# A change to a kernel

A Trainium2 kernel in Tile. Each change is traced through the code before it is run; then its result is given, and at the end why.

## The inputs

From the reference program:

~~~python
D_MODEL = 1024
BATCH = 1
SEQ = 1024
DEPTH = 1
DEC_BATCH = 8
DEC_SEQ = 8
PAST_LEN = 2048
PAGE_SIZE = 128
SSM_WIDTH = D_MODEL // 2
SSM_GROUP = 16
SSM_GROUPS = SSM_WIDTH // SSM_GROUP
SSM_STATE = 64
DT_MIN = 0.001
DT_MAX = 0.1
N_HEADS = 8
Q_LORA = 384
KV_LORA = 256
QK_NOPE = 64
QK_ROPE = 32
QK_HEAD = QK_NOPE + QK_ROPE
V_HEAD = 64
ROPE_THETA = 10000.0
ATTN_SCALE = QK_HEAD ** -0.5
Q_BLOCK = 128
D_FF = ((8 * D_MODEL // 3 + 255) // 256) * 256
PLE_DIM = 256
EPS = 1e-6
SPLIT_POINTS = (SSM_WIDTH,
                SSM_WIDTH + Q_LORA,
                SSM_WIDTH + Q_LORA + KV_LORA,
                SSM_WIDTH + Q_LORA + KV_LORA + QK_ROPE,
                SSM_WIDTH + Q_LORA + KV_LORA + QK_ROPE + D_MODEL)
D_IN = SPLIT_POINTS[-1] + D_MODEL
kernel_name = 'hybrid_s5_mla_decoder_step'
_first_inputs = setup_inputs
_narrow_inputs = setup_inputs
~~~

The reference program's inputs, by name, type and shape:

~~~text
x_prompt: float32 [1, 1024, 1024]
x_sample: float32 [8, 8, 1024]
p_prompt: float32 [1, 1, 1024, 256]
p_sample: float32 [1, 8, 8, 256]
cache_ckv: float32 [1, 160, 128, 256]
cache_kpe: float32 [1, 160, 128, 32]
state_ssm_re: float32 [1, 8, 32, 64]
state_ssm_im: float32 [1, 8, 32, 64]
page_table: int32 [8, 16]
norm_attn_g: float32 [1, 1024]
w_in: float32 [1, 1024, 3232]
q_norm_g: float32 [1, 384]
w_uq: float32 [1, 384, 8, 96]
kv_norm_g: float32 [1, 256]
w_uk: float32 [1, 256, 8, 64]
w_uv: float32 [1, 256, 8, 64]
q_norm_nope_g: float32 [1, 64]
q_norm_rope_g: float32 [1, 16]
k_norm_nope_g: float32 [1, 64]
k_norm_rope_g: float32 [1, 16]
ssm_lam_re: float32 [1, 32, 64]
ssm_lam_im: float32 [1, 32, 64]
ssm_log_dt: float32 [1, 32]
ssm_b_re: float32 [1, 32, 64, 16]
ssm_b_im: float32 [1, 32, 64, 16]
ssm_c_re: float32 [1, 32, 16, 64]
ssm_c_im: float32 [1, 32, 16, 64]
ssm_d: float32 [1, 512]
w_glu: float32 [1, 512, 512]
w_branch_a: float32 [1, 512, 1024]
w_branch_b: float32 [1, 512, 1024]
w_out: float32 [1, 1024, 1024]
norm_ffn_g: float32 [1, 1024]
w_gate: float32 [1, 1024, 2816]
w_up: float32 [1, 1024, 2816]
w_down: float32 [1, 2816, 1024]
norm_ple_g: float32 [1, 1024]
w_ple_gate: float32 [1, 1024, 1024]
w_ple: float32 [1, 256, 1024]
~~~

## The kernel

This version passes the check below. Parts that the changes do not touch are left out, as marked.

~~~python
import math
from collections import deque
from contextlib import ExitStack
import numpy as np
import concourse.bass as bass
import concourse.tile as tile
from concourse import mybir
from concourse._compat import with_exitstack
F32 = mybir.dt.float32
F32R = mybir.dt.float32r
I32 = mybir.dt.int32
AF = mybir.ActivationFunctionType
# ... lines 13 to 15 left out
DRAM = bass.MemoryType.DRAM
# ... lines 17 to 20 left out
NT = SEQ + NS
CH = ((0, 368), (368, 728), (728, 1088))
# ... lines 23 to 30 left out
FT = 22
FBLK = (4, 4, 4, 4, 3, 3)
# ... lines 33 to 38 left out
WRB = 2
# ... lines 40 to 58 left out
QKORD = (7, 6, 5, 4, 2, 3, 1, 0)
PTN = 4
NYP = (1, 2, 2)
ORD = 'stp'
PPG = 4
PPY = 24
LY = (1, 2)
LV = 2
PSL = 2
# ... lines 68 to 73 stand in the diff
        self.total = 0
        self.tags = {}
        self.live = {}
        self.n = 0
        self.grow(pool, n)
    def get(self, shape, dt=F32, name="t"):
        if not self.q:
            raise RuntimeError("arena full: " + " ".join(sorted(self.live.values())))
        tag = self.q.popleft()
        self.n += 1
        nm = f"{name}_{self.n}"
        t = tag[0].tile(list(shape), dt, name=nm, tag=tag[1])
        self.tags[id(t)] = (tag, t)
        self.live[id(t)] = name
        return t
    def free(self, *ts):
        for t in ts:
            if isinstance(t, (list, tuple)):
                self.free(*t)
                continue
            tag, _ = self.tags.pop(id(t))
            del self.live[id(t)]
            self.q.append(tag)
# ... lines 97 to 103 left out
def body(ctx, tc, I, O):
    nc = tc.nc
    V, A, G, PE, SP = nc.vector, nc.scalar, nc.gpsimd, nc.tensor, nc.sync
    ctx.enter_context(tc.manual_schedule())
    cp = ctx.enter_context(tc.tile_pool(name="const", bufs=1))
    wp = ctx.enter_context(tc.tile_pool(name="wp", bufs=2))
    dr = ctx.enter_context(tc.tile_pool(name="dram", bufs=1, space=DRAM))
    cnt = [0]
    def T(pool, shape, dt=F32, name="c", tag=None, **k):
        cnt[0] += 1
        nm = f"{name}{cnt[0]}"
        return pool.tile(list(shape), dt, name=nm, tag=tag or nm, **k)
    cst = T(cp, list(I["cst"].shape), name="cst")
# ... lines 117 to 133 left out
    gt = T(cp, list(I["gains"].shape), name="gains")
    SP.dma_start(gt, I["gains"])
    g_attn, g_ffn, g_ple = gt[:, 0:8], gt[:, 8:16], gt[:, 16:24]
    g_qn, g_kvn = gt[:, 24:27], gt[:, 27:29]
    g_qrope, g_krope, g_qnope, g_knope = (gt[:, 31 + i:32 + i] for i in range(4))
    g_k96 = gt[0:96, 29:30]
    ssm_d = gt[:, 35:39]
    Rt = T(cp, [128, NTT], name="Rt")
    fin = T(cp, [128, 32, 9], name="fin")
# ... lines 143 to 158 stand in the diff
            h = T(wp, [128, 8, 128], F32R, "wh", tag="wh")
            l = T(wp, [128, 8, 128], F32R, "wl", tag="wl")
            A.activation(h, r, AF.Copy)
            V.tensor_tensor(l, r, f(h), op=ALU.subtract)
            his[u], los[u] = h, l
            nxt["split"] = u + 1
            w_load()
    def w_block():
        b = nxt["blk"]
# ... lines 168 to 174 stand in the diff
        nxt["blk"] = -(-nxt["blk"] // 8) * 8
        w = w_block()
        u = nxt["blk"] // 8
        nxt["blk"] += 7
        return his[u].rearrange("p b c -> p (b c)"), los[u].rearrange("p b c -> p (b c)")
    side = []
    def spawn(gen, wait=0):
        side.append([gen, wait])
    def tick(n=1):
        for s in list(side):
            s[1] -= n
            if s[1] <= 0:
                try:
                    s[1] = next(s[0]) or 1
                except StopIteration:
                    side.remove(s)
    def drain():
        while side:
            tick(1000)
    sb = ctx.enter_context(tc.tile_pool(name="sb", bufs=1))
    S = Arena(sb, N_SLOTS)
    def split(hi, lo, x, g=None, leng=None):
        if g is None:
            A.activation(hi, x, AF.Copy)
            (leng or V).tensor_tensor(lo, x, f(hi), op=ALU.subtract)
        else:
            A.activation(hi, x, AF.Copy, scale=g)
            V.scalar_tensor_tensor(lo, x, g, f(hi), op0=ALU.mult, op1=ALU.subtract)
    def mm3(ps, xh, xl, first, last, w=None, chunks=CH, tk=True):
        wh, wl = w or w_block()
        for j, (a, b) in enumerate(((wh, xh), (wh, xl), (wl, xh))):
            for c, (c0, c1) in enumerate(chunks):
                PE.matmul(ps[c][:, :c1 - c0], a, b[:, c0:c1], start=first and j == 0, stop=last and j == 2)
        if tk:
            tick()
    def rsqrt(out, x, n, t1, t2):
        V.tensor_scalar(t1, x, 1.0 / n, EPS, op0=ALU.mult, op1=ALU.add)
        V.tensor_scalar(out.bitcast(I32), t1.bitcast(I32), -0.5, 1597463007.0, op0=ALU.mult, op1=ALU.add)
        for _ in range(3):
# ... lines 214 to 216 left out
    def rsqrt_pool(out, x, n, t1, t2):
        G.tensor_scalar(t1, x, 1.0 / n, EPS, op0=ALU.mult, op1=ALU.add)
        V.tensor_scalar(out.bitcast(I32), t1.bitcast(I32), -0.5, 1597463007.0, op0=ALU.mult, op1=ALU.add)
        for _ in range(3):
# ... lines 221 to 224 left out
    def small(shape, dt=F32):
        return T(cp, shape, dt, "sm", tag="sm%d" % int(np.prod(shape[1:])), bufs=2 if np.prod(shape[1:]) > 200 else 4)
    def token_sums(x, k, ind, n, y=1):
        h = S.get([k, NT], F32R, "sh")
        l = S.get([k, NT], F32R, "sl")
        A.activation(h, x, AF.Copy)
        V.tensor_tensor(l, x, f(h), op=ALU.subtract)
# ... lines 232 to 234 left out
        for t in range(NTT):
            for j, z in enumerate((h, l)):
                PE.matmul(p[:, t * n:t * n + n], z[:, TOK[t]:TOK[t] + 128], ind, start=j == 0, stop=j == 1)
        S.free(h, l)
        return p[:, :NTT * n].rearrange("p (t n) -> p t n", n=n)
    def run(gen):
        try:
            while True:
                next(gen)
        except StopIteration as e:
            return e.value
    def row_bcast(psget, cols, out):
        for t0, t1 in ((0, 4), (4, 8), (8, 9)):
            p = psget()
            for t in range(t0, t1):
                PE.transpose(p[:, (t - t0) * 128:(t - t0 + 1) * 128], cols[:, t:t + 1].to_broadcast([128, 128]), ident)
            if t0 < 8:
                A.activation(out[:, t0 * 128:t1 * 128], p, AF.Copy)
            else:
                A.activation(out[:, 1024:1088], p[:, 64:128], AF.Copy)
    def stats(acc, n, out, rb, y=(1, 1, 2)):
        V.tensor_tensor(acc[0], acc[0], acc[1], op=ALU.add)
        S.free(acc[1])
        yield y[0]
        p = yield from token_sums(acc[0], 128, onesr[:, 0:2], 2, y[1])
# ... lines 260 to 262 left out
    def sum_squares(k, x, acc):
        if k < 2:
            A.activation(acc[k], x, AF.Square)
        else:
            s = S.get([128, NT], name="sq")
            A.activation(s, x, AF.Square)
            (V if k % 2 == 0 else G).tensor_tensor(acc[k % 2], acc[k % 2], s, op=ALU.add)
            S.free(s)
    gaS = T(dr, [8, 128, NT], name="gaS")
    gbS = T(dr, [8, 128, NT], name="gbS")
    maS = T(dr, [8, 128, NT], name="maS")
    uS = T(dr, [4, 128, NT], name="uS")
    yS = T(dr, [4, 8, 16, 8, NCHK], name="yS")
    zS = T(dr, [4, 128, NT], name="zS")
    boS = T(dr, [4, 128, NT], name="boS")
    pM = ctx.enter_context(tc.tile_pool(name="psM", bufs=1, space=PSUM))
    psA = tc.tile_pool(name="psA", bufs=1, space=PSUM)
    pA = psA.__enter__()
    mi = [0]
    def d3():
        return [T(pA, [128, 512], F32, "d", tag="d", bufs=6) for _ in range(3)]
# ... lines 284 to 291 left out
    A.activation(warm, warm, AF.Copy)
    xh, xl = [], []
    acc = [S.get([128, NT], name="acc") for _ in range(2)]
    xs = []
    for k in range(8):
        x = S.get([128, NT], name="x")
        SP.dma_start(x, I["xT"][k])
# ... lines 299 to 301 left out
    SP.dma_start(cst, I["cst"])
    spA = S.get([128, 96 + 512], name="spA")
    SP.dma_start(spA, I["spA"])
    Bab = S.get([128, 2, 32, 16], name="Bab")
    SP.dma_start(Bab, I["Bab"])
    ps2 = [d3(), d3()]
    uraw = []
    def u_raw(m):
        t = S.get([128, NT], name="ur")
        for c, (c0, c1) in enumerate(CH):
            A.activation(t[:, c0:c1], ps2[m][c][:, :c1 - c0], AF.Copy)
        uraw.append(t)
    for k in range(8 + ULAG):
        if k < 8:
            h = S.get([128, NT], F32R, "xh")
            l = S.get([128, NT], F32R, "xl")
            if k == 1:
                w_split()
            split(h, l, xs[k], g_attn[:, k:k + 1])
            if k == 0:
                w_split()
            sum_squares(k, xs[k], acc)
            xh.append(h)
            xl.append(l)
            S.free(xs[k])
        for m, kk in ((0, k), (1, k - ULAG)):
            if 0 <= kk < 8:
                mm3(ps2[m], xh[kk], xl[kk], kk == 0, kk == 7, w=(his[m][:, kk], los[m][:, kk]), tk=False)
        if k == 7:
            for r, x in ((onesr, ones), (ind8r, ind8), (roper, ropeind)):
                A.activation(r, x, AF.Copy)
            Rb = S.get([128, NT], name="Rb")
            st_gen = stats(acc, 1024, Rt, Rb, AY)
            next(st_gen)
            u_raw(0)
            w_split()
            next(st_gen)
    u_raw(1)
    nxt["blk"] = 16
    spawn(st_gen, AY[0])
    def mtile(evac):
        ps = d3()
        for k in range(8):
            mm3(ps, xh[k], xl[k], k == 0, k == 7)
        evac(ps)
    def ev_gate(m, dst):
        def ev(ps):
            t = S.get([128, NT], name="gt")
            for c, (c0, c1) in enumerate(CH):
                V.tensor_tensor(t[:, c0:c1], ps[c][:, :c1 - c0], Rb[:, c0:c1], op=ALU.mult)
            o = S.get([128, NT], name="go")
            A.activation(o, t, AF.Sigmoid)
            G.dma_start(dst[m], o)
            S.free(t, o)
        return ev
    def u_store(m, src):
        t = S.get([128, 8, NCHK], name="u")
        for c, (c0, c1) in enumerate(CH):
            V.tensor_tensor(t[:, :, c0 // 8:c1 // 8].rearrange("p s j -> p j s"),
                            src[c].rearrange("p (j s) -> p j s", s=8),
                            Rb[:, c0:c1].rearrange("p (j s) -> p j s", s=8), op=ALU.mult)
        G.dma_start(uS[m].rearrange("p (s j) -> p s j", s=8), t)
        S.free(t)
    def ev_u(m):
        def ev(ps):
            if m == 2:
                for i in range(2):
                    u_store(i, [uraw[i][:, c0:c1] for c0, c1 in CH])
                    S.free(uraw[i])
            u_store(m, [ps[c][:, :c1 - c0] for c, (c0, c1) in enumerate(CH)])
        return ev
    Cab = S.get([128, 2, 32, 16], name="Cab")
    SP.dma_start(Cab, I["Cab"])
    SM = {}
    def ssm_tables():
        lamr, lami, ldt = spA[:, 0:32], spA[:, 32:64], spA[:, 64:96]
        tn = [0]
        tp = [S.get([128, 32, 32], name="tiny") for _ in range(2)]
# ... lines 380 to 388 left out
        def frac(p):
            k = tiny()
            V.tensor_scalar(k, p, MAGIC, MAGIC, op0=ALU.add, op1=ALU.subtract)
            return tt(p, k, ALU.subtract)
        def fine_exp(out, x, sh):
            b = [S.get(sh, name="fe") for _ in range(4)]
# ... lines 395 to 398 left out
            V.tensor_scalar(k, k, MAGIC, None, op0=ALU.subtract)
# ... lines 400 to 417 left out
        thl = tt(th, thh, ALU.subtract)
# ... lines 419 to 422 left out
        def ts(a, c):
# ... lines 424 to 426 left out
        s1 = frac(ts(thh, I1))
        s2 = frac(ts(thl, I1))
        s3 = frac(ts(thh, I2))
        rest = tt(ts(thl, I2), ts(thh, I3), ALU.add)
        tot = tt(tt(tt(s1, s2, ALU.add), s3, ALU.add), rest, ALU.add)
        t1h = tiny()
        V.tensor_scalar(t1h, tot, 3072.0, 3072.0, op0=ALU.add, op1=ALU.subtract)
        t1l = tt(tt(tt(tt(s1, t1h, ALU.subtract), s2, ALU.add), s3, ALU.add), rest, ALU.add)
        b3 = [128, 32, 33]
        jb = jmul[:, None, :].to_broadcast(b3)
        ph = S.get(b3, name="ph")
        kk = S.get(b3, name="kk")
        st = S.get(b3, name="st")
        ct = S.get(b3, name="ct")
        yield 1
        def wrap():
            V.tensor_scalar(kk, ph, MAGIC, MAGIC, op0=ALU.add, op1=ALU.subtract)
            V.tensor_tensor(ph, ph, kk, op=ALU.subtract)
        G.tensor_tensor(ph, jb, t1h[:, :, None].to_broadcast(b3), op=ALU.mult)
# ... lines 446 to 450 left out
        V.tensor_tensor(ph, ph, kk2, op=ALU.add)
# ... lines 452 to 454 left out
        V.tensor_scalar(ph2, ph, 0.25, None, op0=ALU.add)
        V.tensor_scalar(kk2, ph2, MAGIC, MAGIC, op0=ALU.add, op1=ALU.subtract)
        G.tensor_tensor(ph2, ph2, kk2, op=ALU.subtract)
        yield 2
        A.activation(st, ph, AF.Sin, scale=TWO_PI)
        A.activation(ct, ph2, AF.Sin, scale=TWO_PI)
# ... lines 461 to 472 left out
        V.tensor_scalar(Prs, Pr, sgn, None, op0=ALU.mult)
        V.tensor_scalar(Pin, Pi, -1.0, None, op0=ALU.mult)
        V.tensor_scalar(PiS, Pi, nsgn, None, op0=ALU.mult)
# ... lines 476 to 485 left out
        V.tensor_scalar(f2, fi, nsgn, None, op0=ALU.mult)
# ... lines 487 to 489 left out
        BB = S.get([128, 2, 32, 16], name="BB")
# ... lines 491 to 499 left out
        SM.update(st=st, ct=ct, pw=pw, pw2=pw2, BB=BB, Pr=Pr, Pi=Pi, Prs=Prs, Pin=Pin, PiS=PiS, pm=pm)
    def ssm_block(q):
        g0 = 8 * q
        gs = slice(g0, g0 + 8)
        Pr, Prs, Pin, PiS, pm, BB, st, ct = (SM[k] for k in ("Pr", "Prs", "Pin", "PiS", "pm", "BB", "st", "ct"))
# ... lines 505 to 519 left out
        by = [128, 8, 8, 16]
        G.tensor_tensor(Y, BB[:, 0, gs, None, :].to_broadcast(by), Pr[:, gs, 0:8, None].to_broadcast(by), op=ALU.mult)
        V.tensor_tensor(Y2, BB[:, 1, gs, None, :].to_broadcast(by), PiS[:, gs, 0:8, None].to_broadcast(by), op=ALU.mult)
        V.tensor_tensor(Y, Y, Y2, op=ALU.add)
# ... lines 524 to 555 left out
        G.tensor_tensor(Tc, Ac, Bc, op=ALU.mult)
        V.tensor_tensor(t1, As, Bs, op=ALU.mult)
        V.tensor_tensor(Tc, Tc, t1, op=ALU.subtract)
        G.tensor_tensor(Ts, As, Bc, op=ALU.mult)
        V.tensor_tensor(t2, Ac, Bs, op=ALU.mult)
        V.tensor_tensor(Ts, Ts, t2, op=ALU.add)
# ... lines 562 to 583 left out
        V.tensor_tensor(t1, t1, t2, op=ALU.add)
# ... lines 585 to 600 left out
        V.tensor_tensor(e1, e1, e2, op=ALU.add)
# ... lines 602 to 652 left out
        for c, (c0, c1) in enumerate(CH):
# ... lines 654 to 668 left out
        for c, (c0, c1) in enumerate(CH):
# ... lines 670 to 684 left out
        V.tensor_tensor(r2, Rt, Rt, op=ALU.mult)
        V.tensor_tensor(r2, r2, pq[:, :, 0], op=ALU.mult)
        rsqrt(F1, r2, 384, small([128, NTT]), small([128, NTT]))
        V.tensor_tensor(F1, F1, Rt, op=ALU.mult)
        V.tensor_tensor(F2, F1, F1, op=ALU.mult)
# ... lines 690 to 721 left out
    def k_rotary():
# ... lines 723 to 728 left out
        V.tensor_tensor(r, x, cs[0], op=ALU.mult)
        G.tensor_tensor(sw, sw, cs[1], op=ALU.mult)
        yield 2
        V.tensor_tensor(r, r, sw, op=ALU.add)
# ... lines 733 to 736 left out
        hx = S.get([8, 512], name="hexp")
# ... lines 738 to 741 left out
        A.activation(x, r, AF.Copy, scale=g_krope[0:48])
# ... lines 743 to 758 left out
    drain()
# ... lines 760 to 767 left out
        ps = d3()
        for c, (c0, c1) in enumerate(CH):
# ... lines 770 to 772 left out
        for c, (c0, c1) in enumerate(CH):
            A.activation(row[:, c0:c1], ps[c][:8, :c1 - c0], AF.Copy)
        S.free([x[0] for x in sqs])
# ... lines 776 to 784 left out
    def sq_split(x, ind):
        k = x.shape[0]
        hl = [S.get([k, NT], F32R, "sq") for _ in range(2)]
# ... lines 788 to 792 left out
        ps = d3()
# ... lines 794 to 797 left out
        for c, (c0, c1) in enumerate(CH):
# ... lines 799 to 829 left out
        split(h, l, x, leng=G)
# ... lines 831 to 839 left out
        A.activation(Qh, q, AF.Copy, scale=g_qnope)
# ... lines 841 to 843 left out
        V.scalar_tensor_tensor(Ql, q, g_qnope, f(Qh), op0=ALU.mult, op1=ALU.subtract)
# ... lines 845 to 849 left out
        G.tensor_tensor(Kl, kk, f(Kh), op=ALU.subtract)
# ... lines 851 to 856 left out
        for hh_, ts in ((2 * m + 1, odd), (2 * m, even)):
# ... lines 858 to 907 left out
        ps = d3()
# ... lines 909 to 912 left out
        for c, (c0, c1) in enumerate(CH):
# ... lines 914 to 931 left out
    G.tensor_scalar(rq, rq, SCALE, 1.0, op0=ALU.mult, op1=ALU.mult)
# ... lines 933 to 935 left out
    psC = tc.tile_pool(name="psC", bufs=1, space=PSUM, reuse_waits="tile")
# ... lines 937 to 939 left out
    def p_set(j):
        P = [S.get([128, 1024], name="P") for _ in range(4)]
# ... lines 942 to 963 left out
    def qk(h, i):
# ... lines 965 to 968 left out
        for c0 in range(0, n, 512):
# ... lines 970 to 976 left out
        for _ in range(QKLAG):
            yield
        P = Pt[h % 2][i]
# ... lines 980 to 983 left out
    def pv(h, g, kt):
        last = 4 * g + 3
# ... lines 986 to 988 left out
        c0 = max(kt - 4 * g, 0) * 128
# ... lines 990 to 996 left out
        hl = ptb[ptn[0] % PTN]
        ptn[0] += 1
        split(hl[:, 0, c0:], hl[:, 1, c0:], p[:, c0:])
        for _ in range(PVLAG):
# ... lines 1001 to 1039 left out
        for _ in range(len(active)):
# ... lines 1041 to 1061 left out
    def d_prep():
# ... lines 1063 to 1077 left out
        for k in range(2):
# ... lines 1079 to 1083 left out
            A.activation(qtil[:, k].rearrange("p b h q -> p h b q"), p.rearrange("p (h b q) -> p h b q", h=8, b=8), AF.Copy)
        S.free(wT)
        wuA = S.get([128, 2, 2, 256], F32R, name="wuA")
        split(wuA[:, :, 0], wuA[:, :, 1], wuk[:, :, 0:256])
        yield 1
        WB = [S.get([128, 2, 384], F32R, "WB") for _ in range(2)]
        for k in range(2):
            split(WB[k][:, 0, 64:320], WB[k][:, 1, 64:320], wuk[:, k, 256:512])
# ... lines 1092 to 1098 left out
        G.tensor_tensor(qrs[32:64], qf, f(qrs)[0:32], op=ALU.subtract)
# ... lines 1100 to 1102 left out
        DP.update(wuA=wuA, WB=WB, qtil=qtil, qrs=qrs, knew=knew)
        yield DPW[2]
        DP.update(olat=S.get([128, 2, NH, NB, NQ], name="olat"), sqt=S.get([128, 2, 2, 256], name="sqd"))
# ... lines 1106 to 1119 left out
    def chain(b, q=1):
        s, ms, kss, _ = st_.pop(b)
# ... lines 1122 to 1132 left out
        PE.transpose(p[0:64, 0:128], mx, ident)
# ... lines 1134 to 1137 left out
        PE.transpose(p[:, 0:64], m2.to_broadcast([64, 128]), ident[0:64, 0:64])
        V.tensor_tensor(s, s, p[:, None, 0:64].to_broadcast([128, NBLK, 64]), op=ALU.subtract)
# ... lines 1140 to 1142 left out
        PP = []
        def weights(j):
            PP.append(S.get([128, 8, 128], F32R, "PP"))
            split(PP[j][:, :, 0:64], PP[j][:, :, 64:128], s[:, 8 * j:8 * j + 8], leng=G)
        weights(0)
        pn = ppn[b % 2]
        split(pn[:, 0:64], pn[:, 64:128], s[:, 16])
# ... lines 1150 to 1155 left out
        def pv(i):
            if i < NPAGE:
                st, mv = PP[i // 8][:, i % 8], nat[i // 2][:, :, i % 2]
            else:
                st, mv = pn, cnat.rearrange("p j k c -> p j (k c)")
            for j in range(2):
                PE.matmul(o[:, 0:256], st, mv[:, j], start=i == 0 and j == 0, stop=i == NBLK - 1 and j == 1)
        for g in range(8 + NLAG):
            if g < 8:
                n = S.get([128, 2, 2, 256], F32R, "nat")
                x = rawN[4 * b + g // 2][:, 2 * (g % 2):2 * (g % 2) + 2]
                split(n[:, 0], n[:, 1], x, leng=V if q > 1 and g % LV else G)
                nat.append(n)
                if g % 2:
                    S.free(rawN.pop(4 * b + g // 2))
# ... lines 1171 to 1183 left out
        PE.matmul(p[:, 0:1], sm.rearrange("p a c -> p (a c)"), ones[:, 0:1], start=True, stop=True)
# ... lines 1185 to 1187 left out
        A.activation(ob, o[:, 0:256], AF.Copy, scale=rs)
        yield CW[7] * q
        p = m1("mA") if b >= NB - 2 else T(pD, [128, 512], F32, "c", tag="c", bufs=1)
        for k in range(2):
            PE.matmul(p[:, k * 64:(k + 1) * 64], ob[:, k * 128:(k + 1) * 128], fold, start=True, stop=True)
        A.activation(DP["olat"][:, :, :, b, :], p[:, 0:128].rearrange("p (k h q) -> p k h q", k=2, h=8), AF.Copy)
    def pair_split(g):
# ... lines 1195 to 1197 left out
        ra = rawT.pop(g)
        t = S.get([128, 2, 2, 256], F32R, "T")
        split(t[:, 0], t[:, 1], ra[:, :, 0:256])
        if i == 0:
            s = S.get([128, NBLK, 64], name="s")
            sk = small([128, 64])
            SP.dma_start(sk, I["smask"][:, 64 * b:64 * b + 64])
            st_[b] = (s, small([128, NPAGE, 8]), small([128, NPAGE]), sk)
            cs = slice(320 * (b % 2), 320 * (b % 2) + 64)
            for k in range(2):
                w = DP["WB"][k]
                split(w[:, 0, cs], w[:, 1, cs], DP["qtil"][:, k, b].rearrange("p h q -> p (h q)"))
# ... lines 1210 to 1212 left out
        A.activation(ks, kr, AF.Copy)
        V.tensor_tensor(ks[64:128], kr[64:128], f(ks)[64:128], op=ALU.subtract)
        kq = T(cp, [128, 2, 32], name="kq", tag="kq", bufs=2)
# ... lines 1216 to 1219 left out
    for h in range(-1, NH):
        if h == NH - 2:
            spawn(d_prep(), DPW[0])
# ... lines 1223 to 1225 left out
        if h < 0:
            drain()
            S.free(ch, cl)
            p_set(1)
            ptb.extend(S.get([128, 2, 512], F32R, "pt") for _ in range(PTN))
        if h + 1 < NH:
            S.free(HT[h + 1])
        if h < 5 and h % 2:
            spawn(pair_prep((h + 1) // 2 + 1), 1)
    while active:
        step()
    drain()
    S.free(Vt, Pa[1], Px, ptb)
    psC.__exit__(None, None, None)
    psD = tc.tile_pool(name="psD", bufs=1, space=PSUM, reuse_waits="tile")
    pD = psD.__enter__()
    def score(b, th, tl, kk, pa=None):
        p = T(pD, [128, 512], F32, "b", tag="b", bufs=3)
        wc = slice(64 * (b % 2), 64 * (b % 2) + 320)
        wq = slice(320 * (b % 2), 320 * (b % 2) + 64)
        qc = slice(256 * (b % 2), 256 * (b % 2) + 64)
        for k in range(2):
            for j, (a, w) in enumerate(((th, 0), (th, 1), (tl, 0))):
                first = k == 0 and j == 0
                st = a[:, k * 128:(k + 1) * 128]
                if pa is not None:
                    PE.matmul(pa, st, wuA[:, k, w], start=first, stop=k == 1 and j == 2)
                    PE.matmul(p[:, 0:320], st, WB[k][:, w, wc], start=first, stop=False)
                else:
                    PE.matmul(p[:, qc], st, WB[k][:, w, wq], start=first, stop=False)
        PE.matmul(p[:, qc], kk, qrs[:, b], start=False, stop=True)
        return p[:, qc], p[:, 64 - 64 * (b % 2):320 - 64 * (b % 2)]
    pas = {}
    def page(n):
        b, i = divmod(n, NPAGE)
        s, ms, _, sk = st_[b]
        t, ks = tts[n // 2], kss_[n // 4]
        if n % 2 == 0:
            pas[0] = T(pD, [128, 512], F32, "a", tag="a", bufs=2)
        pa = pas[0][:, 256 * (n % 2):256 * (n % 2) + 256]
        pq, pk = score(b, t[:, 0, i % 2], t[:, 1, i % 2], ks[:, i % 4], pa)
        if i % 2 == 1:
            S.free(tts.pop(n // 2))
        if i % 4 == 3:
            S.free(kss_.pop(n // 4))
# ... lines 1271 to 1275 left out
        A.activation(s[:, i], pq, AF.Copy)
        if i == NPAGE - 1:
            pq, _ = score(b, cnew[:, 0].rearrange("p k t -> p (k t)"), cnew[:, 1].rearrange("p k t -> p (k t)"), knew)
# ... lines 1279 to 1282 left out
            spawn(chain(b) if b < NB - 1 else last_chain(), 1)
    zh, zl, bh, bl = [], [], [], []
    def load_split(src, hs, ls, n, nk=4):
        xs = []
        for k in range(nk):
            xs.append(S.get([128, NT], name="x"))
            SP.dma_start(xs[k], src[k])
        yield n
        for k in range(nk):
            hs.append(S.get([128, NT], F32R, "h"))
            ls.append(S.get([128, NT], F32R, "l"))
            split(hs[k], ls[k], xs[k])
            S.free(xs[k])
            yield 1
    peS = T(dr, [8, 128, NT], name="peS")
# ... lines 1298 to 1300 left out
    def d_end():
        olat = DP["olat"]
        wuv = S.get([128, 2, 512], name="wuv")
        SP.dma_start(wuv, I["wuv"])
        yield 3
        p = m1()
        for h in range(NH):
            for k in range(2):
                PE.matmul(p[0:64, h * 64:(h + 1) * 64], wuv[:, k, h * 64:(h + 1) * 64],
                          olat[:, k, h].rearrange("p b q -> p (b q)"), start=k == 0, stop=k == 1)
        bos = S.get([64, 512], name="bos")
        A.activation(bos, p[0:64], AF.Copy)
# ... lines 1313 to 1316 left out
        yield from load_split(boS, bh, bl, 4)
    ppn.extend(T(cp, [128, 128], F32R, name="ppn", tag=t) for t in ("idr", "cmr"))
    wuA, WB, qrs, knew, sqt = (DP[k] for k in ("wuA", "WB", "qrs", "knew", "sqt"))
    sqb = [sqt[:, 0], sqt[:, 1]]
    for n in range(NP):
        page_load(n + PLD)
        g = page(n)
        next(g)
        for o in ORD:
            if o == "p" and n % 2 == 0 or o == "P" and n % 2 == 1:
# ... lines 1327 to 1329 left out
            if o == "t":
                tick()
        active.append(g)
        if n == NP - ZPRE:
            spawn(load_split(zS, zh, zl, 2), 1)
# ... lines 1335 to 1337 left out
    psE = tc.tile_pool(name="psE", bufs=1, space=PSUM, reuse_waits="tile")
    pA = psE.__enter__()
    ah, al = [], []
    for m in range(4):
        z = S.get([128, NT], name="z")
        SP.dma_start(z, zS[m])
        ps = d3()
        for k in range(4):
            mm3(ps, zh[k], zl[k], k == 0, k == 3)
# ... lines 1347 to 1349 left out
        for c, (c0, c1) in enumerate(CH):
            A.activation(s[:, c0:c1], ps[c][:, :c1 - c0], AF.Sigmoid)
        V.tensor_tensor(s, s, z, op=ALU.mult)
        split(h, l, s)
        ah.append(h)
        al.append(l)
        S.free(s, z)
    S.free(zh, zl)
    def branch(m, xh_, xl_, gsrc):
        gate = S.get([128, NT], name="gate")
        SP.dma_start(gate, gsrc[m])
        ps = d3()
        for k in range(4):
            mm3(ps, xh_[k], xl_[k], k == 0, k == 3)
# ... lines 1364 to 1386 stand in the diff
        ma = S.get([128, NT], name="ma")
        SP.dma_start(ma, maS[m])
        t = branch(m, bh, bl, gbS)
        V.tensor_tensor(t, t, ma, op=ALU.add)
        h = S.get([128, NT], F32R, "mh")
        l = S.get([128, NT], F32R, "ml")
        split(h, l, t)
        mh.append(h)
# ... lines 1395 to 1402 stand in the diff
            A.activation(a, x, AF.Square)
            acc.append(a)
        else:
            s = S.get([128, NT], name="sq")
# ... lines 1407 to 1419 stand in the diff
        ps = d3()
        for k in range(8):
            mm3(ps, mh[k], ml[k], k == 0, k == 7)
# ... lines 1423 to 1493 stand in the diff
    pe = []
    def pe_load():
        if len(pe) < 8:
            t = S.get([128, NT], name="pe")
            SP.dma_start(t, peS[len(pe)])
            pe.append(t)
    def gate_mm(m):
        ps = d3()
        for k in range(8):
            mm3(ps, xh[k], xl[k], k == 0, k == 7)
        return ps
    for _ in range(3):
        pe_load()
    first = [gate_mm(m) for m in range(2)]
    drain()
    for m in range(8):
        t = S.get([128, NT], name="t")
        ws = [w_block() for _ in range(8)] if m == 7 else None
        ps = first[m] if m < 2 else d3() if ws else gate_mm(m)
        chunks = CH if ws is None else ((0, 416), (416, 832), (832, NT))
        for c, (c0, c1) in enumerate(chunks):
            cs = slice(c0, c1)
            if ws:
                for k in range(8):
                    mm3(ps[c:c + 1], xh[k], xl[k], k == 0, k == 7, w=ws[k], chunks=chunks[c:c + 1])
            V.tensor_tensor(t[:, cs], ps[c][:, :c1 - c0], Rb[:, cs], op=ALU.mult)
            A.activation(t[:, cs], t[:, cs], AF.Sigmoid)
            (V if ws else G).tensor_tensor(t[:, cs], t[:, cs], pe[m][:, cs], op=ALU.mult)
            V.tensor_tensor(t[:, cs], t[:, cs], xr[m][:, cs], op=ALU.add)
# ... lines 1523 to 1526 left out
def _consts():
# ... lines 1528 to 1538 left out
    cols.append(ind.reshape(128, 32))
# ... lines 1540 to 1560 left out
    return cst, np.stack([cos, sin]), m.reshape(128, -1).astype(np.float32), hexp
def _blocks(w, ncols=128):
    k, m = w.shape
    return w.reshape(k // 128, 128, m // 128, 128).transpose(2, 0, 1, 3).reshape(-1, 128, 128)
def _pack(i):
# ... lines 1566 to 1570 left out
    cat = np.concatenate
    a["xT"] = np.ascontiguousarray(cat([i["x_prompt"][0], i["x_sample"].reshape(NS, 1024)], 0).T.reshape(8, 128, NT))
    a["pT"] = np.ascontiguousarray(cat([i["p_prompt"][0, 0], i["p_sample"][0].reshape(NS, 256)], 0).T.reshape(2, 128, NT))
    w_in = i["w_in"][0]
    z16 = np.zeros((1024, 16), np.float32)
    kr = w_in[:, 1152:1184]
    kr = cat([kr[:, :16], z16, kr[:, 16:], z16, kr[:, 16:], z16, kr[:, :16], z16], 1)
    uq = i["w_uq"][0]
    uv = i["w_uv"][0].reshape(2, 128, 4, 128).transpose(0, 2, 1, 3).reshape(-1, 128, 128)
    st = [_blocks(w_in[:, 0:512]), _blocks(w_in[:, 2208:3232]), _blocks(w_in[:, 1184:2208]),
          _blocks(w_in[:, 896:1152]), _blocks(kr), _blocks(w_in[:, 512:896]),
# ... lines 1582 to 1598 stand in the diff
    a["wuk"] = np.ascontiguousarray(i["w_uk"][0].reshape(2, 128, 512).transpose(1, 0, 2))
    a["wuv"] = np.ascontiguousarray(i["w_uv"][0].reshape(2, 128, 512).transpose(1, 0, 2))
    a["wukT"] = np.ascontiguousarray(i["w_uk"][0].transpose(2, 1, 0))
    g = lambda n: i[n][0]
    cols = [g("norm_attn_g").reshape(8, 128).T, g("norm_ffn_g").reshape(8, 128).T, g("norm_ple_g").reshape(8, 128).T,
            g("q_norm_g").reshape(3, 128).T, g("kv_norm_g").reshape(2, 128).T]
    kr_g, qr_g = g("k_norm_rope_g"), g("q_norm_rope_g")
    z32 = np.zeros(32, np.float32)
    cols.append(cat([g("k_norm_nope_g"), kr_g, kr_g, z32])[:, None])
    cols.append(cat([z32, z32, z32, z32])[:, None])
# ... lines 1609 to 1612 left out
    cols.append(g("ssm_d").reshape(4, 128).T)
    a["gains"] = np.ascontiguousarray(cat(cols, 1))
    dup = lambda x, y: cat([x, y], 0)
    lr, li = g("ssm_lam_re").T, g("ssm_lam_im").T
    ld = np.tile(g("ssm_log_dt")[None, :], (128, 1))
    hr = i["state_ssm_re"][0].transpose(2, 1, 0).reshape(64, 256)
    hi = i["state_ssm_im"][0].transpose(2, 1, 0).reshape(64, 256)
    a["spA"] = np.ascontiguousarray(cat([dup(lr, lr), dup(li, li), ld, dup(hr, hi), dup(hi, hr)], 1))
    br, bi = g("ssm_b_re").transpose(1, 0, 2), g("ssm_b_im").transpose(1, 0, 2)
    cr, ci = g("ssm_c_re").transpose(2, 0, 1), g("ssm_c_im").transpose(2, 0, 1)
    a["Bab"] = np.ascontiguousarray(np.stack([dup(br, bi), dup(bi, br)], 1))
    a["Cab"] = np.ascontiguousarray(np.stack([dup(cr, ci), dup(ci, cr)], 1))
    a["pt"] = np.ascontiguousarray(i["page_table"].reshape(1, 128))
    c = i["cache_ckv"][0]
    kp = i["cache_kpe"][0]
    npool = c.shape[0]
    cT = c.transpose(0, 2, 1).reshape(npool, 2, 128, 128).transpose(0, 2, 1, 3).reshape(npool, 128, 256)
    kT = np.tile(kp.transpose(0, 2, 1), (1, 4, 1))
# ... lines 1631 to 1648 stand in the diff
    from concourse.bass_utils import run_bass_kernel_spmd as _run
    nc = _bacc.Bacc("TRN2", target_bir_lowering=False, num_devices=1)
    arrays, ins, outs = {}, {}, {}
    for name, a in _pack(inputs).items():
        arrays[f"in_{name}_dram"] = a
        ins[name] = nc.dram_tensor(f"in_{name}_dram", a.shape, mybir.dt.from_np(a.dtype), kind="ExternalInput").ap()
    for name, shape in _DRAM_OUTS.items():
        outs[name] = nc.dram_tensor(f"out_{name}_dram", shape, F32, kind="ExternalOutput").ap()
    with tile.TileContext(nc) as tc:
# ... lines 1658 to 1660 left out
    y = y.reshape(1024, NT).T
    ckv = ckv.reshape(256, NT).T
    kpe = kpe.reshape(32, NT).T
    re, im = ssm[:64].transpose(2, 1, 0), ssm[64:].transpose(2, 1, 0)
    c = np.ascontiguousarray
    return (c(y[:SEQ])[None], c(y[SEQ:]).reshape(NB, NQ, 1024),
            c(ckv[:SEQ])[None, None], c(kpe[:SEQ])[None, None],
            c(re[:1])[None], c(im[:1])[None],
            c(ckv[SEQ:]).reshape(1, NB, NQ, 256), c(kpe[SEQ:]).reshape(1, NB, NQ, 32),
            c(re[1:])[None], c(im[1:])[None])
~~~

## The check

Each version is built for the chip and then run in the instruction-level simulator with its race detector on. The run must end, and the outputs must be finite and agree with the reference within bounds. A version can fail by a data race, a semaphore race, a deadlock, NaN or inf, wrong values, a read of memory that it has not written, or a refusal by the build. The simulator fills memory that was never written with NaN and refuses most reads of bytes that still belong to an earlier tile. Tile gives a tile its slot at its first write; tiles of one tag take their slots in the order in which the code first writes them, while other ready work may be reordered; a deadlock over slots is found when the kernel is built.

## Change 1, to the kernel above

~~~diff
--- before.py
+++ after.py
@@ -68,6 +68,11 @@
 PLD = 9
 NLAG = 3
 NLD = 2
+HT2 = NT // 2
+HT4 = NT // 4
+U_FF = 51
+U_DN = U_FF + 2 * FT
+PROD = ((1, "a", 1, 0), (2, "b", 1, 1), (6, "a", 0, 0), (5, "c", 1, 0), (7, "a", 0, 0), (3, "c", 0, 1), (4, "a", 0, 1))
 class Arena:
     def __init__(self, pool, n):
         self.q = deque()
@@ -143,16 +148,16 @@
     wsrc = I["wstream"]
     NU = wsrc.shape[0]
     raws, his, los = {}, {}, {}
-    nxt = {"load": 0, "split": 0, "blk": 0}
+    nxt = {"load": 0, "split": 0, "blk": 0, "end": U_FF}
     def w_load():
         u = nxt["load"]
-        if u < NU and u < nxt["split"] + WRB:
+        if u < nxt["end"] and u < nxt["split"] + WRB:
             raws[u] = T(wp, [128, 8, 128], F32, "wr", tag="wr", bufs=WRB)
             SP.dma_start(raws[u], wsrc[u])
             nxt["load"] = u + 1
     def w_split():
         u = nxt["split"]
-        if u < NU:
+        if u < nxt["end"]:
             while nxt["load"] <= u:
                 w_load()
             r = raws.pop(u)
@@ -168,7 +173,7 @@
         nxt["blk"] = b + 1
         u, i = divmod(b, 8)
         if i == 0:
-            while nxt["split"] <= min(u + 1, NU - 1):
+            while nxt["split"] <= min(u + 1, nxt["end"] - 1):
                 w_split()
         return his[u][:, i, :], los[u][:, i, :]
     def w_unit():
@@ -1364,23 +1369,11 @@
         for c, (c0, c1) in enumerate(CH):
             V.tensor_tensor(gate[:, c0:c1], ps[c][:, :c1 - c0], gate[:, c0:c1], op=ALU.mult)
         return gate
-    ph, pl = [], []
-    spawn(load_split(I["pT"], ph, pl, 4, 2), PPY)
     for m in range(8):
         t = branch(m, ah, al, gaS)
         G.dma_start(maS[m], t)
         S.free(t)
     S.free(ah, al)
-    for m in range(8):
-        ps = d3()
-        for k in range(2):
-            mm3(ps, ph[k], pl[k], k == 0, k == 1)
-        t = S.get([128, NT], name="pe")
-        for c, (c0, c1) in enumerate(CH):
-            A.activation(t[:, c0:c1], ps[c][:, :c1 - c0], AF.Copy)
-        SP.dma_start(peS[m], t)
-        S.free(t)
-    S.free(ph, pl)
     drain()
     mh, ml = [], []
     for m in range(8):
@@ -1395,8 +1388,10 @@
         ml.append(l)
         S.free(t, ma)
     S.free(bh, bl)
-    xr, xh, xl = [], [], []
+    xr = []
     acc = []
+    xS = T(dr, [8, 128, NT], name="xS")
+    hS = T(dr, [FT, 128, NT], name="hS")
     def sumsq(k, x):
         if k < 2:
             a = S.get([128, NT], name="acc")
@@ -1407,13 +1402,8 @@
             A.activation(s, x, AF.Square)
             (V if k % 2 == 0 and not SQE else G).tensor_tensor(acc[k % 2], acc[k % 2], s, op=ALU.add)
             S.free(s)
-    def norm_in(k, x, g):
-        h = S.get([128, NT], F32R, "xh")
-        l = S.get([128, NT], F32R, "xl")
-        split(h, l, x, g[:, k:k + 1])
-        xh.append(h)
-        xl.append(l)
-        sumsq(k, x)
+    ph, pl = [], []
+    spawn(load_split(I["pT"], ph, pl, 4, 2), PPY)
     for m in range(8):
         x = S.get([128, NT], name="x")
         SP.dma_start(x, I["xT"][m])
@@ -1423,71 +1413,213 @@
         for c, (c0, c1) in enumerate(CH):
             V.tensor_tensor(x[:, c0:c1], ps[c][:, :c1 - c0], x[:, c0:c1], op=ALU.add)
         xr.append(x)
-        if m < 5:
-            norm_in(m, x, g_ffn)
+        SP.dma_start(xS[m], x)
+        sumsq(m, x)
     S.free(mh, ml)
-    for m in range(5, 8):
-        norm_in(m, xr[m], g_ffn)
+    drain()
     Rt2 = T(cp, [128, NTT], name="Rt2")
-    hh, hl = {}, {}
     Rb = S.get([128, NT], name="Rb")
     spawn(stats(acc, 1024, Rt2, Rb, SY[0:3]), 1)
-    def gu_tile(t):
-        a = S.get([128, NT], name="ga")
-        u = S.get([128, NT], name="gu")
-        def gemm():
-            ps = d3()
-            for k in range(8):
-                mm3(ps, xh[k], xl[k], k == 0, k == 7)
-            return ps
-        def scaled(dst, ps):
-            for c, (c0, c1) in enumerate(CH):
-                V.tensor_tensor(dst[:, c0:c1], ps[c][:, :c1 - c0], Rb[:, c0:c1], op=ALU.mult)
-        pg = gemm()
-        if t == 0:
-            pu = gemm()
+    rg, ru, W = {}, {}, {}
+    ops = {i: [] for i in range(1, 8)}
+    def ff_load(t):
+        if t < FT:
+            rg[t] = T(wp, [128, 8, 128], F32, "rg", tag="wr", bufs=WRB)
+            SP.dma_start(rg[t], wsrc[U_FF + 2 * t])
+            ru[t] = T(wp, [128, 8, 128], F32, "ru", tag="wh")
+            SP.dma_start(ru[t], wsrc[U_FF + 2 * t + 1])
+    def ff_weights(t):
+        if t >= FT:
+            return
+        g, u = rg.pop(t), ru.pop(t)
+        s = T(wp, [128, 2, 4, 128], F32, "ws", tag="wl")
+        a11, a12, a21, a22 = g[:, 0:4], g[:, 4:8], u[:, 0:4], u[:, 4:8]
+        def put(i, x):
+            w = W[t, i] = S.get([128, 2, 4, 128], F32R, "w")
+            split(w[:, 0], w[:, 1], x)
+        put(1, a11)
+        yield
+        put(2, a12)
+        yield
+        V.tensor_tensor(s[:, 0], a21, a22, op=ALU.add)
+        V.tensor_tensor(s[:, 1], s[:, 0], a11, op=ALU.subtract)
+        put(6, s[:, 1])
+        yield
+        put(5, s[:, 0])
+        yield
+        V.tensor_tensor(a21, a11, a21, op=ALU.subtract)
+        put(7, a21)
+        yield
+        V.tensor_tensor(a12, a12, s[:, 1], op=ALU.subtract)
+        put(3, a12)
+        yield
+        put(4, a22)
+        ff_load(t + 2)
+        yield
+    def ff_tokens():
+        xq = list(xr)
+        h = [(x[:, 0:HT2], x[:, HT2:NT]) for x in xq]
+        q = [(*h[2 * p], *h[2 * p + 1]) for p in range(4)]
+        def put(i, x):
+            o = S.get([128, 2, HT2], F32R, "o")
+            split(o[:, 0], o[:, 1], x)
+            ops[i].append(o)
+        for p in range(4):
+            for m in (2 * p, 2 * p + 1):
+                V.scalar_tensor_tensor(xq[m], xq[m], g_ffn[:, m:m + 1], Rb, op0=ALU.mult, op1=ALU.mult)
+            put(1, q[p][0])
+            put(2, q[p][2])
+            yield 1
+        S.free(Rb)
+        for p, (b11, b12, b21, b22) in enumerate(q):
+            V.tensor_tensor(b11, b12, b11, op=ALU.subtract)
+            G.tensor_tensor(b12, b22, b12, op=ALU.subtract)
+            put(3, b22)
+            V.tensor_tensor(b22, b22, b11, op=ALU.subtract)
+            put(6, b22)
+        yield 1
+        for p in range(4):
+            put(5, q[p][0])
+        yield 1
+        for p in range(4):
+            put(7, q[p][1])
+            S.free(xq[2 * p])
+        yield 1
+        for p, (b11, b12, b21, b22) in enumerate(q):
+            V.tensor_tensor(b21, b21, b22, op=ALU.subtract)
+            put(4, b21)
+            S.free(xq[2 * p + 1])
+        yield 1
+    ff_load(0)
+    ff_load(1)
+    for m in range(8):
+        ps = d3()
+        for k in range(2):
+            mm3(ps, ph[k], pl[k], k == 0, k == 1)
+        t = S.get([128, NT], name="pe")
+        for c, (c0, c1) in enumerate(CH):
+            A.activation(t[:, c0:c1], ps[c][:, :c1 - c0], AF.Copy)
+        SP.dma_start(peS[m], t)
+        S.free(t)
+        if m == 4:
             drain()
-        scaled(a, pg)
-        A.activation(a, a, AF.Silu)
+            toks = ff_tokens()
+            wts = ff_weights(0)
+            for _ in range(2):
+                next(wts)
+        if m >= 4:
+            next(toks)
+    S.free(ph, pl)
+    xr = []
+    f0s = [sum(FBLK[:i]) for i in range(len(FBLK))]
+    hh, hl = {}, {}
+    def h_load(d):
+        for t in range(f0s[d], f0s[d] + FBLK[d]):
+            x = S.get([128, NT], name="hx")
+            SP.dma_start(x, hS[t])
+            yield 4
+            hh[t] = S.get([128, NT], F32R, "hh")
+            hl[t] = S.get([128, NT], F32R, "hl")
+            split(hh[t], hl[t], x)
+            S.free(x)
+            yield 2
+    for t in range(FT):
+        last = t == FT - 1
+        bank = {}
+        for i in "abc":
+            bank[i] = [T(pA, [128, 512], F32, "d", tag="d", bufs=6)[:, 0:HT4] for _ in range(2)]
+        a, b, c_ = bank["a"], bank["b"], bank["c"]
+        P = S.get([128, 2, HT2], name="P")
+        gt_ = S.get([128, 2, HT2], name="G")
+        sl = [slice(HT4 * c, HT4 * c + HT4) for c in range(2)]
         if t:
-            pu = gemm()
-        scaled(u, pu)
-        V.tensor_tensor(u, u, a, op=ALU.mult)
-        hh[t] = S.get([128, NT], F32R, "hh")
-        hl[t] = S.get([128, NT], F32R, "hl")
-        split(hh[t], hl[t], u)
-        S.free(a, u)
-    f0s = [sum(FBLK[:i]) for i in range(len(FBLK))]
-    def down(d):
-        ts = list(range(f0s[d], f0s[d] + FBLK[d]))
+            wts = wnext
+        wnext = ff_weights(t + 1)
+        for n, (i, bk, opens, closes) in enumerate(PROD):
+            if t == 0 and n == 0:
+                next(wts)
+                next(toks)
+            w = W.pop((t, i))
+            for c in range(2):
+                for p in range(4):
+                    for j, (wj, xj) in enumerate(((0, 0), (0, 1), (1, 0))):
+                        PE.matmul(bank[bk][c], w[:, wj, p, :], ops[i][p][:, xj, sl[c]],
+                                  start=bool(opens and p == 0 and j == 0), stop=bool(closes and p == 3 and j == 2))
+            S.free(w)
+            if last:
+                S.free(ops[i])
+                if n == 1:
+                    for m in range(8):
+                        xr.append(S.get([128, NT], name="x"))
+                        SP.dma_start(xr[m], xS[m])
+                    nxt.update(load=U_DN, split=U_DN, blk=8 * U_DN, end=NU)
+                    spawn(h_load(0), 1)
+                    w_split()
+                elif n > 1:
+                    tick(4)
+            if t == 0:
+                if n in (1, 2, 3):
+                    next(toks)
+                if n < 4:
+                    next(wts)
+                for _ in range((0, 0, 0, 0, 0, 2, 4)[n]):
+                    next(wnext, 0)
+            elif n == 0:
+                next(wts, 0)
+            else:
+                next(wnext, 0)
+            if i == 1:
+                for c in range(2):
+                    A.activation(P[:, 0, sl[c]], a[c], AF.Copy)
+            elif i == 2:
+                for c in range(2):
+                    V.tensor_tensor(gt_[:, 0, sl[c]], b[c], P[:, 0, sl[c]], op=ALU.add)
+                A.activation(gt_[:, 0], gt_[:, 0], AF.Silu)
+            elif i == 6:
+                for c in range(2):
+                    A.activation(P[:, 1, sl[c]], a[c], AF.Copy)
+            elif i == 5:
+                for c in range(2):
+                    A.activation(P[:, 0, sl[c]], c_[c], AF.Copy)
+            elif i == 7:
+                for c in range(2):
+                    V.tensor_tensor(P[:, 0, sl[c]], a[c], P[:, 0, sl[c]], op=ALU.add)
+            elif i == 3:
+                for c in range(2):
+                    V.tensor_tensor(gt_[:, 1, sl[c]], c_[c], P[:, 1, sl[c]], op=ALU.add)
+                A.activation(gt_[:, 1], gt_[:, 1], AF.Silu)
+                G.tensor_tensor(gt_[:, 1], gt_[:, 1], P[:, 0], op=ALU.mult)
+                S.free(P)
+            else:
+                for c in range(2):
+                    V.tensor_tensor(gt_[:, 0, sl[c]], a[c], gt_[:, 0, sl[c]], op=ALU.mult)
+                SP.dma_start(hS[t], gt_.rearrange("p a n -> p (a n)"))
+                S.free(gt_)
+    drain()
+    def norm_in(k, x, g):
+        h = S.get([128, NT], F32R, "xh")
+        l = S.get([128, NT], F32R, "xl")
+        split(h, l, x, g[:, k:k + 1])
+        xh.append(h)
+        xl.append(l)
+        sumsq(k, x)
+    xh, xl = [], []
+    acc.clear()
+    for d, nf in enumerate(FBLK):
+        ts = list(range(f0s[d], f0s[d] + nf))
+        if d + 1 < len(FBLK):
+            spawn(h_load(d + 1), 1)
         for m in range(8):
             ps = d3()
             for i, t in enumerate(ts):
                 mm3(ps, hh[t], hl[t], i == 0, i == len(ts) - 1)
             for c, (c0, c1) in enumerate(CH):
                 V.tensor_tensor(xr[m][:, c0:c1], ps[c][:, :c1 - c0], xr[m][:, c0:c1], op=ALU.add)
+            if d == len(FBLK) - 1:
+                norm_in(m, xr[m], g_ple)
+        drain()
         for t in ts:
             S.free(hh.pop(t), hl.pop(t))
-    order = ffn_order()
-    for kind, n in order[:-1]:
-        (gu_tile if kind == "g" else down)(n)
-        if kind == "g" and n == FT - 1:
-            S.free(xh, xl)
-    assert order[-1] == ("d", len(FBLK) - 1)
-    xh, xl = [], []
-    acc = []
-    d = len(FBLK) - 1
-    ts = list(range(f0s[d], f0s[d] + FBLK[d]))
-    for m in range(8):
-        ps = d3()
-        for i, t in enumerate(ts):
-            mm3(ps, hh[t], hl[t], i == 0, i == len(ts) - 1)
-        for c, (c0, c1) in enumerate(CH):
-            V.tensor_tensor(xr[m][:, c0:c1], ps[c][:, :c1 - c0], xr[m][:, c0:c1], op=ALU.add)
-        norm_in(m, xr[m], g_ple)
-    for t in ts:
-        S.free(hh.pop(t), hl.pop(t))
-    S.free(Rb)
     Rt3 = T(cp, [128, NTT], name="Rt3")
     Rb = S.get([128, NT], name="Rb")
     spawn(stats(acc, 1024, Rt3, Rb, SY[3:6]), 1)
@@ -1582,17 +1714,16 @@
           _blocks(i["w_uk"][0].reshape(256, 512)),
           _blocks(uq[:, :, 64:80].reshape(384, 128)), _blocks(uq[:, :, 80:96].reshape(384, 128)),
           _blocks(uq[:, :, :64].reshape(384, 512)), np.zeros((6, 128, 128), np.float32), uv,
-          _blocks(i["w_glu"][0]), _blocks(i["w_branch_a"][0]), _blocks(i["w_ple"][0]), _blocks(i["w_branch_b"][0]), _blocks(i["w_out"][0])]
+          _blocks(i["w_glu"][0]), _blocks(i["w_branch_a"][0]), _blocks(i["w_branch_b"][0]), _blocks(i["w_out"][0]), _blocks(i["w_ple"][0])]
     wg, wu, wd = (_blocks(i[k][0]) for k in ("w_gate", "w_up", "w_down"))
-    wg, wu = wg.reshape(FT, 8, 128, 128), wu.reshape(FT, 8, 128, 128)
+    half = [0, 2, 4, 6, 1, 3, 5, 7]
+    wg, wu = wg.reshape(FT, 8, 128, 128)[:, half], wu.reshape(FT, 8, 128, 128)[:, half]
     wd = wd.reshape(8, FT, 128, 128)
-    gu = [cat([wg[t], wu[t]], 0) for t in range(FT)]
-    dn, f0 = [], 0
+    st += [cat([wg[t], wu[t]], 0) for t in range(FT)]
+    f0 = 0
     for n in FBLK:
-        dn.append(wd[:, f0:f0 + n].reshape(-1, 128, 128))
+        st.append(wd[:, f0:f0 + n].reshape(-1, 128, 128))
         f0 += n
-    for kind, n in ffn_order():
-        st.append(gu[n] if kind == "g" else dn[n])
     st += [_blocks(i["w_ple_gate"][0])]
     blk = cat(st, 0)
     a["wstream"] = np.ascontiguousarray(blk.reshape(-1, 8, 128, 128).transpose(0, 2, 1, 3))
@@ -1631,18 +1762,6 @@
     a["recN"] = np.ascontiguousarray(c.reshape(npool * 128, 256))
     a["recT"] = np.ascontiguousarray(cat([cT, kp, kT], 2).reshape(npool * 128, 416))
     return a
-def ffn_order():
-    ends, t = [], 0
-    for n in FBLK:
-        t += n
-        ends.append(t)
-    out, d = [], 0
-    for t in range(FT):
-        out.append(("g", t))
-        while d < len(ends) and t >= min(ends[d], FT - 1):
-            out.append(("d", d))
-            d += 1
-    return out
 _DRAM_OUTS = {"y": (8, 128, NT), "ckv": (2, 128, NT), "kpe": (2, 16, NT), "ssm": (128, 32, 9)}
 def kernel(**inputs):
     import concourse.bacc as _bacc
~~~

### Trace

1. Hunks in order.
   - Constants: HT2=544, HT4=272, U_FF=51, U_DN=95, and the product table PROD.
   - Weight streamer: the bound NU becomes `nxt["end"]`, first U_FF. Tags wr, wh, wl.
   - The ple-projection block and its `spawn` leave the branch-a stage.
   - New DRAM tiles xS and hS. norm_in moves later, and `ph, pl` are loaded beside the w_out loop.
   - Gate/up GEMM becomes seven products. ff_load writes tag wr (rg) and tag wh (ru), ff_weights uses tag wl (ws). PSUM tag d holds six tiles per t.
   - Down projection reads h back from hS, with `nxt.update(load=U_DN, ...)`.
   - _pack reorders the stream. ffn_order goes.

2. Stream units (8 blocks each). w_in pieces give 4+8+8+2+1+3=26. w_uk gives 1 (27). The uq pieces give 3+3+12 blocks plus 6 zero blocks, 24 blocks or 3 units (30). uv gives 1 (31). w_glu is 31–32, branch_a 33–36, branch_b 37–40, w_out 41–48, w_ple 49–50. U_FF=51 agrees. Then 44 gate/up units end at 95 = U_DN, w_down takes 22 units to 117, and w_ple_gate 8 more, so NU=125. Consumption order is a, b, out, ple, which matches the new pack. `wd[:, f0:f0+n]` gives m outer and t inner, as the down loop does.

3. Is the algebra right? `half` puts even K chunks in g[:,0:4] (a11) and odd ones in a12, with the up weights in a21 and a22. q[p] = even chunk (b11, b12), odd chunk (b21, b22). Weights: S1=a21+a22 (5), S2=S1−a11 (6), a11−a21 (7), a12−S2 (3), a22 (4). Tokens: T1=b12−b11 (5), b22−b12 (7), b22 (3), T2=b22−T1 (6), b21−T2 (4). Bank a runs M1, M1+M6, +M7, then +M4' with M4' = a22(b21−T2), which gives C21. Bank c runs M5, then M5+M3. gt_[0] = silu(M1+M2)·C21. gt_[1] = silu(M1+M6+M5+M3)·(M1+M6+M7+M5). These are gate times up for both token halves. Values close.

4. PSUM. a, b and c are separate tiles of one bank each, and 272 fp32 is 1088 B, under 2 KiB. Only the first matmul per bank has start. Product 6 adds onto bits set by product 1. The Trainium skill (PSUM page) allows a synchronised read of a partial sum inside a group, and Tile orders `A.activation(P[:, 0, sl[c]], a[c], ...)` before product 6. First writes go a, b, c, matching tile order. Closes.

5. Generators, t=0: two `next(wts)` before the loop put 1 and 2. At n=0 the first call puts 6, then after-product calls put 5, 7, 3, 4. Each W is put before its pop. wnext makes 2+4 puts in n=5,6, so t=1 has 1, 2, 6, 5, 7, 3 and puts 4 at its n=0. Middle t: six puts at n=1..6. t=21: `ff_weights(22)` returns and `next(wnext, 0)` takes the default. Tokens: four nexts at m=4..7, one at t=0 n=0, then three for n=1,2,3. Operands 4 appear at n=3 and are used at n=6. Closes.

6. Tag order around `ff_load(0)` and `ff_load(1)`. At w_out m=7, k=0, u=48: `while nxt["split"] <= min(u + 1, nxt["end"] - 1)` splits up to 49, so split=50. The `w_load` calls have brought in raw 50 (load=51 = end). Unit 50 is loaded but not split when w_out ends.
   Next in code come ff_load(0) and ff_load(1): `T(wp, ..., "rg", tag="wr", bufs=WRB)` and `T(wp, ..., "ru", tag="wh")`. Only then does the ple loop run. Its first w_block has u=49, i=0, min(50, 50)=50, so it calls w_split for unit 50: `h = T(wp, [128, 8, 128], F32R, "wh", tag="wh")` and `A.activation(h, r, AF.Copy)`.
   So tag wh is first written in the order h48, h49, ru0, ru1, h50. wp has bufs=2.

7. Slots by hand. h48 is done after w_out m=7, so ru0 takes its slot. ru1 needs the slot of h49, which PE reads in ple m=0..3. h50 comes after ru1 in the tag and needs the slot of ru0. Who releases ru0? Its readers are in ff_weights(0): `V.tensor_tensor(s[:, 0], a21, a22, ...)`, `V.tensor_tensor(a21, a11, a21, ...)`, `put(7, a21)` and `put(4, a22)`, each put's split with an `A.activation`. That last put is issued at t=0, n=3.

8. Could the split of unit 50 still go ahead? `ctx.enter_context(tc.manual_schedule())` is in force, taken here to keep each engine in code order; the ACT queue itself is strict FIFO by the Trainium skill (TensorE page). The activation writing h50 is issued in ple m=0, before every activation of put(4). It waits for the release of ru0; the release waits for put(4)'s activation, behind it on the same queue. That is a cycle.
   Even if other work could be reordered, the ring has data edges. put(4) at t=0 leads to nothing that frees h50, but ru1 must be first written before h50, and needs h49 released by ple m=3.

9. A second edge in tag wr: the order is raw49, raw50, rg0, rg1. rg0 takes raw49's slot. rg1 needs raw50 released, whose readers are the activation and subtraction of w_split(50), the same blocked split. On SP, `SP.dma_start(rg[t], ...)` for t=1 stands before ru1's DMA, so ru1 waits on h50 and h50 follows ru1 in tag order. This cycle does not use ACT order at all: h50 → after ru1 (tag wh) → after rg1 (SP queue) → raw50's release → h50's activation.

10. Can a left-out line have split unit 50 earlier? That would put h50 in tag wh while h48 and h49 are both in use. The printed w_out loop calls only mm3, whose w_block stops at 49 for u=48. Lines between the w_out loop and ff_load are printed in the diff, with no w_split; `spawn(load_split(I["pT"], ...))` and stats call none. `wp` is printed with bufs=2, and the wh calls give no bufs. Closes in favour of the cycle.

11. Remaining places. Tag wl: order l48, l49, l50, ws0; ws is written at put 6, after l50, so it has no inversion. Down: at t=21, n=1 `w_split()` takes tag wh after ru21, whose readers ended at t=21 n=0, so that is in order. hS: written by SP from gt_, read by h_load with DRAM dependencies tracked. xS is written from xr before sumsq and read back at the last t, after the in-place token work on other bytes. Arena: steady state near 28 operands, 6 weights and 2 of P and G; N_SLOTS is left out, so no total is formed. If that ran short, the error would come while tracing; nothing printed shows it does.

12. Weighing. The arithmetic, PSUM groups and generator counts hold. The fault is tag order: ru0 and ru1 are written before h50 in a two-slot tag, while ple m=4..7 needs h50. It holds on every schedule by two independent rings. A cycle over slots is met when the kernel is built, before any value is formed. The forecast is a deadlock.

Verdict before the run: it deadlocks (chance of passing: 9 in 100).

### Result

The version deadlocked.

~~~text
DeadlockException: Deadlock detected!
Tile d1132_13415 (needed by I-13418, InstMatmult from kernel.py::212) is waiting for a slot of tag 'd' of pool 'psE' (bufs=6); all of that tag's slots are held by d1124_13358, d1125_13359, d1126_13360, d1129_13389, d1130_13390, d1131_13391.
Tile rg1122_13354 (needed by I-13355, InstDMACopy from kernel.py::1428) is waiting for a slot of tag 'wr' of pool 'wp' (bufs=2); all of that tag's slots are held by rg1120_13350, wr1113_13179.
If the tiles on a line above must be live at the same time, raise bufs= for their tag or give some of them another tag.
  line 1776, in kernel: with tile.TileContext(nc) as tc:
~~~

## Trying a fix

Step 9 found this: `rg1122` is `rg1`, waiting in tag `wr` behind `rg1120` (`rg0`) and `wr1113` (raw 50); `d1132`, ple m=2's first bank, is the backlog. Each `ff_load` must follow the last use of the tiles whose slots it takes.

~~~diff
--- before.py
+++ after.py
@@ -1491,6 +1491,4 @@
             S.free(xq[2 * p + 1])
         yield 1
-    ff_load(0)
-    ff_load(1)
     for m in range(8):
         ps = d3()
@@ -1504,4 +1502,5 @@
         if m == 4:
             drain()
+            ff_load(0)
             toks = ff_tokens()
             wts = ff_weights(0)
@@ -1511,4 +1510,5 @@
             next(toks)
     S.free(ph, pl)
+    ff_load(1)
     xr = []
     f0s = [sum(FBLK[:i]) for i in range(len(FBLK))]
~~~

Unit 50 is now split at ple m=0, ahead of both loads. At m=4 `ru0` follows the last read of h49, at m=3; after the loop `ru1` follows that of h50. `rg0` and `rg1` find raw49 and raw50 already read, and both pairs precede their first `next`. Arena calls keep their order. The remaining risk is a fault hidden so far: values of the seven-product GEMM, or an access the simulator refuses while bank a's group stays open. Chance of passing: 80 in 100.

The patched version stopped with an error in the simulator.

~~~text
RuntimeError: Attempt to read from psum tensor d1157_13661 but that data is in the middle of an accumulation group. 
~~~

### A second try, on top of the first

The build now ends and the simulator runs, so the slot deadlock is gone and a fault behind it shows. The message refuses a read of `d1157_13661`, a PSUM tile of tag `d`, inside an open group. It is likely `a[0]` at t=0, since numbers taken in left-out lines enter the count. `PROD` opens bank a at product 1 and closes it only at product 4, yet the code reads it after products 1, 6 and 7; bank c opens at 5, closes at 3, and is read after 5. Step 4 rested on hardware permission, which the simulator does not grant. With the matmuls written as they are here, each of these reads needs a closed group. Making each product its own group, with the running sums in `P` and the idle `gt_[:, 1]`, avoids adding onto a closed group.

~~~diff
--- before.py
+++ after.py
@@ -73,5 +73,5 @@
 U_FF = 51
 U_DN = U_FF + 2 * FT
-PROD = ((1, "a", 1, 0), (2, "b", 1, 1), (6, "a", 0, 0), (5, "c", 1, 0), (7, "a", 0, 0), (3, "c", 0, 1), (4, "a", 0, 1))
+PROD = ((1, "a", 1, 1), (2, "b", 1, 1), (6, "a", 1, 1), (5, "c", 1, 1), (7, "a", 1, 1), (3, "c", 1, 1), (4, "a", 1, 1))
 class Arena:
     def __init__(self, pool, n):
@@ -1578,20 +1578,22 @@
             elif i == 6:
                 for c in range(2):
-                    A.activation(P[:, 1, sl[c]], a[c], AF.Copy)
+                    V.tensor_tensor(P[:, 1, sl[c]], a[c], P[:, 0, sl[c]], op=ALU.add)
             elif i == 5:
                 for c in range(2):
-                    A.activation(P[:, 0, sl[c]], c_[c], AF.Copy)
+                    V.tensor_tensor(gt_[:, 1, sl[c]], c_[c], P[:, 1, sl[c]], op=ALU.add)
             elif i == 7:
                 for c in range(2):
-                    V.tensor_tensor(P[:, 0, sl[c]], a[c], P[:, 0, sl[c]], op=ALU.add)
+                    V.tensor_tensor(P[:, 0, sl[c]], a[c], gt_[:, 1, sl[c]], op=ALU.add)
+                    V.tensor_tensor(P[:, 1, sl[c]], a[c], P[:, 1, sl[c]], op=ALU.add)
             elif i == 3:
                 for c in range(2):
-                    V.tensor_tensor(gt_[:, 1, sl[c]], c_[c], P[:, 1, sl[c]], op=ALU.add)
+                    V.tensor_tensor(gt_[:, 1, sl[c]], c_[c], gt_[:, 1, sl[c]], op=ALU.add)
                 A.activation(gt_[:, 1], gt_[:, 1], AF.Silu)
                 G.tensor_tensor(gt_[:, 1], gt_[:, 1], P[:, 0], op=ALU.mult)
-                S.free(P)
             else:
                 for c in range(2):
-                    V.tensor_tensor(gt_[:, 0, sl[c]], a[c], gt_[:, 0, sl[c]], op=ALU.mult)
+                    V.tensor_tensor(P[:, 1, sl[c]], a[c], P[:, 1, sl[c]], op=ALU.add)
+                    V.tensor_tensor(gt_[:, 0, sl[c]], P[:, 1, sl[c]], gt_[:, 0, sl[c]], op=ALU.mult)
+                S.free(P)
                 SP.dma_start(hS[t], gt_.rearrange("p a n -> p (a n)"))
                 S.free(gt_)
~~~

Each bank is read only after a `stop`. The sums stay the same: `P[:, 1]` runs M1+M6, then +M7, then +M4'; `gt_[:, 1]` runs M1+M6+M5, then +M3; `P[:, 0]` becomes M1+M6+M7+M5. `P` lives one product longer, and six weights, `P` and `gt_` already coexist at the next t's start, so the peak should not grow. A hidden fault in values or in the hS read-back remains possible. Chance of passing: 82 in 100.

The patched version passed the check.

The run confirms both repairs together: slots are granted in order, and no bank is read in an open group. The patched version was not run on a chip. Both faults are cured for the check. The second was a refusal by the simulator: the hardware rule of step 4 allows a synchronised read inside an open group, so the second patch answers the check rather than a fault that this rule names. The first try's "must follow the last use" is stricter than the slot rule: a load that stands earlier only waits, unless that last use itself waits, directly or through a queue, for the load. The patched version gives up the gate/up prefetch ahead of the ple loop and the accumulation across products in PSUM, which becomes vector adds. That `d1157_13661` is `a[0]` stays a guess resting on left-out lines; no hunk was run alone.

## Why change 1 failed

The rule for slots is the stated one: tiles of one tag are first written in code order. A prefetch may therefore not stand ahead of a split that must still release its slot, when that split itself has to wait for the prefetch, as h50 does behind ru1 in tag wh. Before the change `w_load` and `w_split` alone wrote these tags from the stream, unit by unit, so each raw tile was split before a later unit needed its place.

The second fault lay behind the first. The simulator refuses a read of PSUM data while its accumulation group is open, a rule that its own message gives. It is stricter than the hardware rule that step 4 used. The old gate/up GEMM kept it: its `mm3` set `stop` at `k == 7`, and `scaled` read the banks after that. `PROD` instead left banks a and c open across products whose partial sums are read.

On a chip. The build stops while the instructions are being ordered, so no program exists and nothing reaches a chip.

The trace in hindsight. Step 9 decided the first fault by the wr ring.

- Step 8, "leads to nothing that frees h50": the release of ru0 is the slot that step 7 has h50 waiting for.
- Step 12, "two independent rings": as steps 7 to 9 draw them, both put ru1 ahead of h50 in tag wh. The message prints no wh wait, so step 7's ring is code reasoning, not run separately.

Steps 8 and 9 lean on `manual_schedule` keeping queue order, an assumption that the result fits, so step 12's "on every schedule" says more than they show.

Step 4 closed the group reads on the hardware rule, and step 12 repeats that the PSUM groups hold. For the check they did not: the first try's run was refused for such a read. The deadlock had hidden it, since the build stopped before any read was simulated.

The arena doubt of step 11 is settled: `Arena.get` raises while the code is traced, and the failing version got past that.

To carry over. When a prefetch is put into tags that a streaming weight loader also uses, list each tag's first writes in code order and check whether a unit already loaded but not yet split gets its tile after the prefetch. If one does, neither the prefetch nor that split may wait for a slot that only the other, or work queued behind it, frees. Then check that no PSUM read falls inside an open group, which this simulator refuses: a deadlock at build hides such a refusal.
